# A change to a kernel

A Trainium2 kernel in raw Bass. Each change is traced through the code before it is run; then its result is given, and at the end why.

## The inputs

From the reference program:

~~~python
D_MODEL = 1024
BATCH = 1
SEQ = 256
DEPTH = 2
GRID_W = 64
CTX_LEN = 256
N_MIXERS = 3
MOD_CHUNKS = 6
NORM_EPS = 1e-6
SGU_CHUNK = 128
SGU_WIDTH = 2 * D_MODEL
SGU_GROUPS = 8
SGU_GROUP_DIM = SGU_WIDTH // SGU_GROUPS
POOL_WINDOWS = (2, 4, 8, 16)
POOL_WIDTH = D_MODEL
POOL_GROUPS = len(POOL_WINDOWS)
POOL_GROUP_DIM = POOL_WIDTH // POOL_GROUPS
HEAD_DIM = 128
N_Q_HEADS = D_MODEL // HEAD_DIM
N_KV_HEADS = 2
Q_PER_KV = N_Q_HEADS // N_KV_HEADS
AXIS_DIM = HEAD_DIM // 2
ROPE_THETA = 10000.0
ATTN_BLOCK = 128
PEER_HEADS = 8
PEER_KEYS = 128
PEER_EXPERTS = PEER_KEYS * PEER_KEYS
PEER_TOPK = 16
PEER_QDIM = 256
PEER_HALF = PEER_QDIM // 2
PEER_CHUNK = 128
kernel_name = 'hybrid_diffusion_sgu_pool_gqa_peer'
_drawn_inputs = setup_inputs
def setup_inputs(seed: int = 0) -> dict:
    key = jax.random.key(seed)
    ks = iter(jax.random.split(key, 32))
    def nrm(shape, scale):
        return jax.random.normal(next(ks), shape, jnp.float32) * scale
    d = D_MODEL
    n_sgu = len(range(0, DEPTH, N_MIXERS))
    n_pool = len(range(1, DEPTH, N_MIXERS))
    n_attn = len(range(2, DEPTH, N_MIXERS))
    qkv_w = (N_Q_HEADS + 2 * N_KV_HEADS) * HEAD_DIM
    return {
        'x': nrm((BATCH, SEQ, d), 1.0),
        'c': nrm((BATCH, d), 1.0),
        'ctx': nrm((BATCH, CTX_LEN, d), 1.0),
        'c_ctx': nrm((d,), 1.0),
        'ada_w': nrm((DEPTH, d, MOD_CHUNKS * d), 0.5 * d ** -0.5),
        'ada_b': nrm((DEPTH, MOD_CHUNKS * d), 0.02),
        'norm1_g': 1.0 + nrm((DEPTH, d), 0.05),
        'norm2_g': 1.0 + nrm((DEPTH, d), 0.05),
        'sgu_w_in': nrm((n_sgu, d, 2 * SGU_WIDTH), d ** -0.5),
        'sgu_v_gain': 1.0 + nrm((n_sgu, SGU_WIDTH), 0.05),
        'sgu_w_s': nrm((n_sgu, SGU_GROUPS, SGU_CHUNK, SGU_CHUNK), SGU_CHUNK ** -0.5),
        'sgu_b_s': 1.0 + nrm((n_sgu, SGU_GROUPS, SGU_CHUNK), 0.05),
        'sgu_w_out': nrm((n_sgu, SGU_WIDTH, d), SGU_WIDTH ** -0.5),
        'pool_w_in': nrm((n_pool, d, POOL_WIDTH), d ** -0.5),
        'pool_w_grp': nrm((n_pool, POOL_GROUPS, POOL_GROUP_DIM, POOL_GROUP_DIM), POOL_GROUP_DIM ** -0.5),
        'pool_scale': 1.0 + nrm((n_pool, POOL_WIDTH), 0.05),
        'pool_w_out': nrm((n_pool, POOL_WIDTH, d), POOL_WIDTH ** -0.5),
        'attn_w_qkv': nrm((n_attn, d, qkv_w), d ** -0.5),
        'attn_q_gain': 1.0 + nrm((n_attn, HEAD_DIM), 0.05),
        'attn_k_gain': 1.0 + nrm((n_attn, HEAD_DIM), 0.05),
        'attn_w_o': nrm((n_attn, N_Q_HEADS * HEAD_DIM, d), (N_Q_HEADS * HEAD_DIM) ** -0.5),
        'peer_w_q': nrm((DEPTH, d, PEER_HEADS * PEER_QDIM), d ** -0.5),
        'peer_k1': nrm((DEPTH, PEER_HEADS, PEER_KEYS, PEER_HALF), PEER_HALF ** -0.5),
        'peer_k2': nrm((DEPTH, PEER_HEADS, PEER_KEYS, PEER_HALF), PEER_HALF ** -0.5),
        'peer_u': nrm((DEPTH, PEER_EXPERTS, d), d ** -0.5),
        'peer_v': nrm((DEPTH, PEER_EXPERTS, d), PEER_HEADS ** -0.5),
        'final_gain': 1.0 + nrm((d,), 0.05),
    }
def setup_inputs(seed=0):
    import zlib
    import numpy as np
    out = dict(_drawn_inputs(seed))
    spreads = {}
    factors = {'norm2_g': 2.966, 'sgu_v_gain': 4.01, 'sgu_b_s': 4.168, 'pool_scale': 4.04}
    for name, (base, spread) in spreads.items():
        noise = np.random.default_rng([zlib.crc32(name.encode()), seed]).standard_normal(out[name].shape)
        drawn = base * np.exp(spread * noise) if base else spread * noise
        out[name] = __import__('jax').numpy.asarray(drawn.astype(out[name].dtype))
    for name, factor in factors.items():
        out[name] = (out[name] * factor).astype(out[name].dtype)
    return out
~~~

## The kernel

This version passes the check below. Parts that the changes do not touch are left out, as marked.

~~~python
from contextlib import ExitStack
import concourse.bass as bass
import numpy as np
from concourse import mybir
P = 128
D = 1024
KT = D // P
T = 256
TT = T // P
LAYERS = 2
CHUNKS = 6
EPS = 1e-6
SGU_W = 2048
SGU_FT = SGU_W // P
# ... lines 15 to 22 left out
RAW = 4
BANKS = 4
HALF = 512
BAND = KEYS // 2
# ... lines 27 to 32 left out
BASE = {}
TOTAL = 0
for _name, _layer, _tiles in STREAM:
    BASE[_name, _layer] = TOTAL
    TOTAL += _tiles
def build(nc, xt_d, c_d, ada_d, adab_d, n1_d, n2_d, fg_d, w_in_d, vg_d, ws_d, bs_d, w_out_d, p_in_d, p_grp_d,
# ... lines 39 to 43 left out
    stream_dram = {("w_v", 0): w_in_d[SGU_FT:2 * SGU_FT], ("w_u", 0): w_in_d[0:SGU_FT], ("w_out", 0): w_out_d,
                   ("p_in", 1): p_in_d, ("p_out", 1): p_out_d}
    for layer in range(LAYERS):
# ... lines 47 to 49 left out
    ctx = ExitStack()
    with ctx:
        def sb(name, shape, dt=fp32, at=None):
            return (at or ctx).enter_context(nc.sbuf_tensor(name, shape, dt))
        def sem(name):
            return ctx.enter_context(nc.semaphore(name))
        XT = sb("XT", [P, KT, T])
        with ExitStack() as one:
            raw = [sb(f"raw{s}", [P, KT * P], at=one) for s in range(RAW)]
        wL = [sb(f"wL{s}", [P, KT * P], f32r) for s in range(RAW)]
        wH = [sb(f"wH{s}", [P, KT * P], f32r) for s in range(RAW)]
# ... lines 61 to 64 left out
        hH, hL = hX[:, :, 0, :], hX[:, :, 1, :]
# ... lines 66 to 71 left out
        with ExitStack() as one:
            oneE = sb("oneE", [P, GRP, BAND], fp16, at=one)
            oneA0 = sb("oneA0", [P, GRP, 2, BAND], fp16, at=one)
            selK = sb("selK", [P, 2, T, 2], bf16, at=one)
        with ExitStack() as one:
            iota = sb("iota", [P, KEYS], at=one)
# ... lines 78 to 85 stand in the diff
        adab = sb("adab", [P, LAYERS * CHUNKS * KT])
        n1 = sb("n1", [P, LAYERS * KT])
        n2 = sb("n2", [P, LAYERS * KT])
        fg = sb("fg", [P, KT])
        vg = sb("vg", [P, SGU_FT])
        ps = sb("ps", [P, KT])
        csT = sb("csT", [P, KT])
        gs = sb("gs", [P, 5, KT])
        eps = sb("eps", [P, 1])
        mean_w = sb("mean_w", [P, P])
        ident = sb("ident", [P, P])
# ... lines 97 to 101 left out
        inv = sb("inv", [P, TT])
        cond = sb("cond", [P, D])
        selG = sb("selG", [P, T, 2, 2], fp16)
        with ExitStack() as mix:
            UV = sb("UV", [P, 32, T], at=mix)
# ... lines 107 to 109 left out
            sq = sb("sq", [P, KT, T], at=mix)
# ... lines 111 to 118 left out
        with ExitStack() as ad:
            ada_f = [sb(f"ada_f{x}", [P, D], at=ad) for x in range(16)]
        with ExitStack() as ad:
            sb("under_ada_m", [P, 112 * T], at=ad)
            ada_m = [sb(f"ada_m{x}", [P, D], at=ad) for x in range(4)]
# ... lines 124 to 130 left out
            S = sb("S", [P, TT, 2 * HEADS, KEYS], at=tk)
# ... lines 132 to 141 left out
            zsum = sb("zsum", [P, TT * HEADS], at=tk)
        with ExitStack() as rr:
            R = sb("R", [P, EXP_TILES, T], at=rr)
        with ExitStack() as oo:
# ... lines 146 to 152 stand in the diff
        s_keys = sem("s_keys")
        s_small = sem("s_small")
        s_const = sem("s_const")
        s_silu = sem("s_silu")
# ... lines 157 to 159 left out
        s_hl = sem("s_hl")
        s_sum = sem("s_sum")
        s_query = sem("s_query")
        s_query_sum = sem("s_query_sum")
# ... lines 164 to 170 stand in the diff
        s_l0 = sem("s_l0")
        s_l1 = sem("s_l1")
        s_low = sem("s_low")
        s_low_p = sem("s_low_p")
        s_pe = sem("s_pe")
# ... lines 176 to 182 left out
        s_rstd = sem("s_rstd")
        s_first_l = sem("s_first_l")
        s_xn = sem("s_xn")
        s_hf = sem("s_hf")
        s_hH = sem("s_hH")
        s_hin = sem("s_hin")
# ... lines 189 to 193 left out
        s_sv = sem("s_sv")
# ... lines 195 to 226 left out
        def modcol(layer, chunk, j=0, n=KT):
            at = (layer * CHUNKS + chunk) * KT + j
            return mod[:, at:at + n]
# ... lines 230 to 234 left out
        small_loads = [(n2[:, :], n2_d), (fg[:, :], fg_d), (vg[:, :], vg_d), (ps[:, :], ps_d), (bs[:, :, :], bs_d),
                       (ws[:, :, :], ws_d)]
        BIAS, SMALL = 16 * len(bias_loads), 16 * len(small_loads)
        NORMS = 2 * LAYERS + 1
        ADA_FRONT, ADA_U0, ADA_V0, ADA_U1 = 2 * KT, 5 * KT, 6 * KT, 11 * KT
# ... lines 240 to 247 stand in the diff
        QUERY_NARROW, QUERY_WIDE = 3, 13
        ACT_PER_LAYER = QUERY_NARROW + EXP_TILES
        SEARCH = BAND
        NARROW = 4
# ... lines 252 to 268 left out
        def _(sp):
            def load(src, base, i, s, first=False):
                if not first:
                    sp.wait_ge(s_pe, 4 * i + (base + s - 3))
                tile = src[s] if first else src[ds(4 * i + s, 1)]
                sp.dma_start(raw[s % RAW][:, :], tile).then_inc(s_raw[s % RAW], 16)
            def load_ada(place, m):
                sp.wait_ge(s_acc, m - len(place) + 1)
# ... lines 277 to 313 stand in the diff
                src, base = stream_dram[name, layer], BASE[name, layer]
                done = 0
                if name == "w_q":
                    for s in range(4):
                        load(src, base, 0, s)
                    if layer == 0:
                        sp.wait_ge(s_mixed, SGU_FT)
                    else:
                        sp.wait_ge(s_pooled, PG)
                    sp.wait_ge(s_raw[0], 4 * base + 16)
                    sp.dma_start(spare[:, :], src[4]).then_inc(s_raw[0], 16)
# ... lines 325 to 351 left out
            for p in range(4):
                sp.wait_ge(s_hf, p + 1)
                sp.dma_start(out_d[:, 2 * p:2 * p + 2, :], hf[:, 2 * p:2 * p + 2, :]).then_inc(s_out, 16)
            sp.wait_ge(s_out, 64)
        @block.gpsimd
        def _(pool):
            pool.memset(ident[:, :], 0.0).then_inc(s_const, 1)
            pool.memset(mean_w[:, :], 1.0 / D).then_inc(s_const, 1)
# ... lines 360 to 363 left out
            pool.affine_select(out=ident[:, :], in_=ident[:, :], compare_op=ALU.not_equal, fill=1.0, base=0,
                               pattern=[[-1, P]], channel_multiplier=1).then_inc(s_const, 1)
            def low_second(base, i, s, n=1, place=None):
# ... lines 367 to 372 stand in the diff
                    nc.gpsimd.tensor_tensor(wL[t % RAW][:, at:at + HALF], raw[t % RAW][:, at:at + HALF],
                                            wH[t % RAW][:, at:at + HALF].bitcast(fp32), ALU.subtract).then_inc(s_first_l, 1)
            def low_whole(base, i, s):
                pool.wait_ge(s_h, 4 * i + (base + s + 1))
                nc.gpsimd.tensor_tensor(wL[s % RAW][:, :], raw[s % RAW][:, :], wH[s % RAW][:, :].bitcast(fp32),
                                        ALU.subtract).then_inc(s_low_p, 1)
# ... lines 379 to 393 stand in the diff
                    pool.wait_ge(s_l1, BASE["w_q", 1] - HALVES[1])
                for t in range(16):
                    low_second(BASE["w_q", layer], 0, t, place=spare if t == 4 else None)
                with pool.Fori(0, SEARCH // 4) as i:
                    for s in range(4):
                        low_whole(end, i, s)
                if layer == 0:
                    pool.wait_ge(s_h, BASE["p_in", 1] + 3)
                    pool.wait_ge(s_acc, ADA_U1)
                    pool.dma_start(UV[:, 0:8, :], p_grp_d).then_inc(s_late, 16)
                    pool.wait_ge(s_pe, BASE["v", 0] + 116)
# ... lines 405 to 407 left out
        def _(act):
            def split_high(base, i, s, place=None):
                act.wait_ge(s_raw[s % RAW], 16 * i + (base + s) // 4 * 16 + 16)
                nc.scalar.activation(wH[s % RAW][:, :], (place or raw[s % RAW])[:, :], ACT.Copy).then_inc(s_h, 1)
            def ahead(base, i, s):
                split_high(base, i, s + 3)
# ... lines 414 to 419 left out
            def high_h(n, k):
                act.wait_ge(s_xn, KT * n + k + 1)
                nc.scalar.activation(hH[:, k, :], sq[:, k, :], ACT.Identity,
                                     bias=modcol(n // 2, 3 * (n % 2), k, 1)).then_inc(s_hH, 1)
# ... lines 424 to 430 left out
            def gated_high(f, count):
                act.wait_ge(s_gf, count)
                nc.scalar.activation(gH[:, f, :], UV[:, SGU_FT + f, :], ACT.Copy).then_inc(s_gH, 1)
# ... lines 434 to 437 left out
            for dst, src in bias_loads:
                act.dma_start(dst, src).then_inc(s_bias, 16)
            act.wait_ge(s_first, 16)
            nc.scalar.activation(csT[:, :], csT[:, :], ACT.Silu).then_inc(s_silu, 1)
            act.wait_ge(s_const, 5)
# ... lines 443 to 473 stand in the diff
                    def tokens_squared(g):
                        for c in range(TT):
                            act.wait_ge(s_bank_a, 4 + 4 * g + 2 * c + 2)
# ... lines 477 to 491 stand in the diff
                            tokens_squared(3)
                            act.wait_ge(s_ssq, 1)
                            nc.scalar.activation(vstd[:, :], ssum[:, :], ACT.Sqrt, bias=eps[:, :], scale=1.0 / SGU_W)\
                                .then_inc(s_vstd, 1)
                        ahead(W_U, t // 4, t % 4)
                        act.wait_ge(s_pe, W_U + t + 1)
                        nc.scalar.activation(UV[:, t, :], ring[t % 4][:, 0:T], ACT.Gelu).then_inc(s_bank_a, 1)
                        for f in HIGH_AT.get(t, ()):
                            gated_high(f, f + 1)
                    gated_high(14, 15)
# ... lines 502 to 507 stand in the diff
                                ahead(W_OUT, j // 2, 2 * (j % 2) + kk)
                            if j == 0 and kk:
                                warm_root()
# ... lines 511 to 515 left out
                else:
# ... lines 517 to 522 left out
                    def tile_out(j):
                        act.wait_ge(s_pe, base + j + 1)
# ... lines 525 to 639 left out
                last = BAND // 4 - 1
# ... lines 641 to 657 left out
                last = BAND // 4 - 1
# ... lines 659 to 676 left out
                for tt in range(TT):
                    nc.scalar.activation(otok[:, tt, 0:512], O[2 * tt][:, :], ACT.Copy).then_inc(s_oc_a, 1)
                act.wait_ge(s_pe, base + EXP_TILES)
                nc.scalar.activation(otok[:, 1, 512:1024], O[3][:, :], ACT.Copy).then_inc(s_oc_a, 1)
# ... lines 681 to 685 left out
        def _(dve):
            steps = [0]
            def step(ins):
                steps[0] += 1
                ins.then_inc(s_vstep, 1)
                return steps[0]
# ... lines 692 to 700 stand in the diff
                                        ALU.subtract).then_inc(s_l0, 4)
            def low_tile(base, i, s):
                dve.wait_ge(s_h, 4 * i + (base + s + 1))
                nc.vector.tensor_tensor(wL[s % RAW][:, :], raw[s % RAW][:, :], wH[s % RAW][:, :].bitcast(fp32),
                                        ALU.subtract).then_inc(s_low, 1)
            def ahead(base, i, s):
                low_first(base, i, s + 2)
            def ahead_whole(base, i, s):
                low_tile(base, i, s + 2)
# ... lines 710 to 721 stand in the diff
                last = step(nc.vector.tensor_tensor(mod[:, lo:hi], mod[:, lo:hi], adab[:, lo:hi], ALU.add))
                after(last)
                if unit is not None:
                    last = step(nc.vector.tensor_scalar(mod[:, lo:hi], mod[:, lo:hi], unit, None, ALU.mult))
                for m in norms:
                    gain = (n1, n2)[m % 2]
                    last = step(nc.vector.scalar_tensor_tensor(gs[:, m, :], modcol(m // 2, 3 * (m % 2) + 1), 1.0,
                                                               gain[:, m // 2 * KT:m // 2 * KT + KT], ALU.add, ALU.mult))
                after(last)
            def inverse_root(n):
                dve.wait_ge(s_std, TT * (n + 1))
                nc.vector.reciprocal(inv[:, :], std[:, :]).then_inc(s_inv, 1)
            def scaled(n, k):
                nc.vector.scalar_tensor_tensor(sq[:, k, :], XT[:, k, :], gs[:, n, k:k + 1], O[2][:, 0:T], ALU.mult,
                                               ALU.mult).then_inc(s_xn, 1)
            def low_h(n, k):
                dve.wait_ge(s_hH, KT * n + k + 1)
                nc.vector.scalar_tensor_tensor(hL[:, k, :], sq[:, k, :], modcol(n // 2, 3 * (n % 2), k, 1),
                                               hH[:, k, :].bitcast(fp32), ALU.add, ALU.subtract).then_inc(s_hin, 1)
            def norm(n):
                inverse_root(n)
                dve.wait_ge(s_rstd, n + 1)
                if n == NORMS - 1:
                    for k in range(KT):
                        ins = nc.vector.scalar_tensor_tensor(hf[:, k, :], XT[:, k, :], fg[:, k:k + 1], O[2][:, 0:T], ALU.mult,
# ... lines 747 to 765 left out
            def window_ready(g):
                def ends(row):
                    return row.rearrange("p (b e) -> p b e", e=PAD)[:, 0:T // PAD:T // PAD - 1, :]
                place, hi_t, lo_t = window(0), ends(window(1)), ends(window(2))
# ... lines 770 to 776 left out
                after(step(nc.vector.tensor_scalar(lo_t, ends(place), -half, 0.0, ALU.add, ALU.max)))
                after(step(nc.vector.tensor_tensor(hi_t, hi_t, lo_t, ALU.subtract)))
                step(nc.vector.reciprocal(ends(window(3 + g)), hi_t))
            nc.vector.memset(tick[:, 1:2], 0.0).then_inc(s_bank_v, 4)
# ... lines 781 to 810 stand in the diff
                if layer == 0:
                    m = ADA_FRONT
                    def gate_tile(f):
                        dve.wait_ge(s_mixed, f + 1)
                        g = f // (SGU_FT // SGU_G)
                        nc.vector.scalar_tensor_tensor(
                            hf[:, f % 8, :].rearrange("p (c t) -> p c t", c=TT),
                            O[f % 4][:, 0:T].rearrange("p (c t) -> p c t", c=TT), vg[:, f:f + 1],
                            bs[:, g:g + 1, :].to_broadcast([P, TT, P]), ALU.mult, ALU.add).then_inc(s_sv, 1)
                    def gate_by(f):
                        dve.wait_ge(s_sv, f + 1)
                        dve.wait_ge(s_bank_a, 4 + SGU_FT + f + 1)
                        nc.vector.tensor_tensor(UV[:, SGU_FT + f, :], hf[:, f % 8, :], UV[:, f, :], ALU.mult)\
                            .then_inc(s_gf, 1)
                    def gated_low(f):
                        dve.wait_ge(s_gH, f + 1)
# ... lines 827 to 834 stand in the diff
                            dve.wait_ge(s_vc, 8)
                            nc.vector.tensor_reduce(ssum[:, :], ssq[:, :].rearrange("p (c f) -> p c f", c=TT), AX.X,
                                                    ALU.add).then_inc(s_ssq, 1)
                        if t == 1:
                            dve.wait_ge(s_small, SMALL)
                            dve.wait_ge(s_vstd, 1)
                            after(step(nc.vector.reciprocal(ssum[:, :], vstd[:, :])))
                            for c in range(TT):
                                nc.vector.tensor_scalar(wsn[:, c, :], ws[:, :, :].rearrange("p g t -> p (g t)"),
                                                        ssum[:, c:c + 1], None, ALU.mult).then_inc(s_vn, 1)
# ... lines 845 to 852 left out
                        for f in LOW_AT.get(t, ()):
                            gated_low(f)
                    gate_by(14)
# ... lines 856 to 870 stand in the diff
                        dve.wait_ge(s_pe, W_OUT + 4 * (j // 2) + 3 + j % 2)
                        residual(0, 2, j, ring[j % 4]).then_inc(s_bank_v, 1)
                else:
# ... lines 874 to 879 left out
                    def pooled_low(n):
                        dve.wait_ge(s_gH, SGU_FT + n + 1)
                        f = POOL_ORDER[n]
                        nc.vector.scalar_tensor_tensor(gL[:, n, :], pool_bank(n)[:, 0:T], ps[:, f:f + 1],
                                                       gH[:, n, :].bitcast(fp32), ALU.mult, ALU.subtract).then_inc(s_gL, 1)
# ... lines 885 to 1180 left out
                dve.wait_ge(s_pe, base + EXP_TILES)
                nc.vector.tensor_copy(otok[:, 0, 512:1024], O[1][:, :]).then_inc(s_oc_v, 1)
                for j in range(KT):
                    if j % 2 == 0:
                        dve.wait_ge(s_ot, layer * 4 + j // 2 + 1)
                    residual(layer, 5, j, ring[j // 2], j % 2).then_inc(s_res, 1)
# ... lines 1187 to 1190 left out
        def _(pe):
            mm = nc.tensor.matmul
            def tile_product(base, i, s, bank, xH, xL, k0=0, first=True, last=True, pairs=None, whole=None, by_pool=None):
                if whole is not None:
                    pe.wait_ge(s_low, 4 * i + (base - WHOLE[whole] + s + 1))
# ... lines 1196 to 1202 stand in the diff
                    a, b = wH[s % RAW][:, k * P:k * P + P], wL[s % RAW][:, k * P:k * P + P]
                    mm(bank[:, 0:T], a, xH[:, k0 + k, :], start=(first and k == 0), stop=False)
                    mm(bank[:, 0:T], a, xL[:, k0 + k, :], start=False, stop=False)
                    ins = mm(bank[:, 0:T], b, xH[:, k0 + k, :], start=False, stop=(last and k == KT - 1))
                ins.then_inc(s_pe, 1)
            def first_tiles(base, n, emptied, before, count):
                def high(t, k):
                    mm(ring[t][:, 0:T], wH[t][:, k * P:k * P + P], hH[:, k, :], start=(k == 0), stop=False)
                    mm(ring[t][:, 0:T], wL[t][:, k * P:k * P + P], hH[:, k, :], start=False, stop=False)
                def low(t, k):
                    ins = mm(ring[t][:, 0:T], wH[t][:, k * P:k * P + P], hL[:, k, :], start=False, stop=(k == KT - 1))
                    if k == KT - 1:
                        ins.then_inc(s_pe, 1)
                def weights(half, tiles):
                    pe.wait_ge((s_l0, s_l1)[half], base - HALVES[base >= BASE["p_in", 1]] + tiles)
                for t in range(count):
                    pe.wait_ge(emptied, before + t + 1)
                for k in range(KT):
# ... lines 1221 to 1230 left out
                    pe.wait_ge(s_hin, KT * n + k + 1)
                    for t in range(2):
                        low(t, k)
                if count > 2:
                    weights(1, 3)
                    for k in range(4, KT):
                        high(2, k)
                        low(2, k)
            def gate_block(g, s, kk):
# ... lines 1240 to 1250 stand in the diff
                    mm(gate_bank(g, tt)[:, :], a, low, start=False, stop=False)
                if g == 0:
                    pe.wait_ge(s_hin, k + 1)
                for tt in range(TT):
                    ins = mm(gate_bank(g, tt)[:, :], hL[:, k, tt * P:tt * P + P], high, start=False, stop=(k == KT - 1))
                if kk:
                    ins.then_inc(s_pe, 1)
            def stage(name, layer, emptied, before, lo=0, hi=None, **made):
                base = BASE[name, layer]
                tiles = {n: t for n, l, t in STREAM}[name]
                with pe.Fori(lo // 4, (tiles if hi is None else hi) // 4) as i:
                    for s in range(4):
                        pe.wait_ge(emptied, 4 * i + (before + s + 1))
                        tile_product(base, i, s, ring[s], hH, hL, **made)
            def mean(n, j):
                pe.wait_ge(s_sq, KT * n + j + 1)
                for tt in range(TT):
# ... lines 1268 to 1277 stand in the diff
                for _ in range(n):
                    mm((ring[3] if bank is None else bank)[:, 0:P], mean_w[:, :], ident[:, :], start=True, stop=True)
            def mix_tile(f):
                if f == 0:
                    pe.wait_ge(s_vn, TT)
                if f >= 4:
                    pe.wait_ge(s_sv, f - 3)
                for c in range(TT):
                    ins = mm(O[f % 4][:, c * P:c * P + P], vtok[:, c, f * P:f * P + P],
                             wsn[:, c, f // (SGU_FT // SGU_G) * P:f // (SGU_FT // SGU_G) * P + P], start=True, stop=True)
                ins.then_inc(s_mixed, 1)
            def group_product(n):
# ... lines 1290 to 1296 left out
                for kk in range(2):
                    at, k = (2 * f + kk) * P, f // 2 * 2 + kk
                    ins = mm(pool_bank(n)[:, 0:T], wg[:, at:at + P], vtok[:, 0, k * T:k * T + T],
                             start=(kk == 0), stop=(kk == 1))
                ins.then_inc(s_pg, 1)
            def scores(layer, j):
# ... lines 1303 to 1309 left out
                for tt in range(TT):
                    ins = mm(score_bank(b, tt)[:, j % 4 * P:j % 4 * P + P], UV[:, j, tt * P:tt * P + P],
                             keys[:, j % 2, j // 2, :], start=True, stop=True)
                    if j % 4 == 3:
                        ins.then_inc(s_sc, 1)
# ... lines 1315 to 1321 stand in the diff
            keep_clock(6)
# ... lines 1323 to 1337 stand in the diff
                        for f in MIX_AT.get(t, ()):
                            mix_tile(f)
                    for t in range(2 * KT):
                        i, s = t // 4, t % 4
                        j, kk = 2 * i + s % 2, s // 2
# ... lines 1343 to 1350 left out
                        if t == 13:
                            pe.wait_ge(s_sv, SGU_FT)
                else:
# ... lines 1354 to 1356 left out
                    def out_blocks(j, lo, hi):
                        for k in range(lo, hi):
# ... lines 1359 to 1365 left out
                            ins = mm(ring[j % 4][:, 0:T], b, gH[:, k, :], start=False, stop=(k == KT - 1))
# ... lines 1367 to 1389 left out
                    for j in range(2, KT):
                        pe.wait_ge(s_bank_v, 2 * KT + j + 1)
                        tile_product(BASE["p_out", 1], j // 4, j % 4, ring[j % 4], gH, gL)
                        mean(3, j - 2)
                if layer == 0:
# ... lines 1395 to 1400 stand in the diff
                spread(n)
                keep_clock(5)
                before = ACT_EVACS + ACT_PER_LAYER * layer + QUERY_NARROW
# ... lines 1404 to 1408 left out
                def query_product(i, s):
                    base, bank = BASE["w_q", layer], ring[s]
                    for k in range(KT):
                        if k % 4 == 0:
                            pe.wait_ge((s_l0, s_l1)[k // 4], base - HALVES[layer] + 4 * i + s + 1)
                        mm(bank[:, :], wH[s][:, k * P:k * P + P], hX[:, k, :, :].rearrange("p two t -> p (two t)"),
                           start=(k == 0), stop=False)
                        ins = mm(bank[:, 0:T], wL[s][:, k * P:k * P + P], hH[:, k, :], start=False, stop=(k == KT - 1))
                    ins.then_inc(s_pe, 1)
                first_tiles(BASE["w_q", layer], n, s_bank_a, before - QUERY_NARROW, QUERY_NARROW)
# ... lines 1419 to 1426 left out
                def grids(i, x, band):
                    pe.wait_ge(s_one, 2 * i + ((2 * layer + band) * NGRP + x + 1))
                    for t in range(GRP):
                        grid = (O, ring)[band][x][:, t * BAND:(t + 1) * BAND]
                        for part in range(2):
                            ins = mm(grid, oneB[x][:, t, :], oneA[x][:, t, part, :], start=(part == 0), stop=(part == 1))
                    ins.then_inc(s_grid, 1)
                def wide_product(base, i, s, bank, lows, made):
                    pe.wait_ge(lows, 4 * i + (base - made + s + 1))
                    for k in range(KT):
                        mm(bank[:, :], wH[s][:, k * P:k * P + P], hX[:, k, :, :].rearrange("p two t -> p (two t)"),
                           start=(k == 0), stop=False)
                        ins = mm(bank[:, 0:T], wL[s][:, k * P:k * P + P], hH[:, k, :], start=False, stop=(k == KT - 1))
# ... lines 1440 to 1451 left out
                for a in range(3):
                    for tt in range(TT):
                        ins = nc.tensor.transpose(O[a][:, tt * P:tt * P + P], sel[:, a, tt, :], ident[:, :])
# ... lines 1455 to 1473 left out
                def values(i, s, first=False, last=False):
                    pe.wait_ge(s_gL2, 4 * i + (layer * EXP_TILES + s + 1))
                    pe.wait_ge(s_low, 4 * i + (base - WHOLE[layer] + s + 1))
                    for half in range(2):
                        high = wH[s][:, half * HALF:half * HALF + HALF]
                        low = wL[s][:, half * HALF:half * HALF + HALF]
                        for tt in range(TT):
# ... lines 1481 to 1485 left out
                            ins = mm(o[:, :], b, high, start=False, stop=last)
# ... lines 1487 to 1508 left out
                for j in range(KT):
# ... lines 1510 to 1514 left out
                    for tt in range(TT):
                        ins = nc.tensor.transpose(ring[j // 2][:, (j % 2) * T + tt * P:(j % 2) * T + tt * P + P],
                                                  otok[:, tt, j * P:j * P + P], ident[:, :])
                    if j % 2:
                        ins.then_inc(s_ot, 1)
# ... lines 1520 to 1526 left out
def tiles_of(w, n_in):
    n = w.shape[-1]
    w = w.reshape(n_in, KT, P, n // P, P).transpose(3, 0, 2, 1, 4)
    return np.ascontiguousarray(w.reshape(n // P * n_in, P, KT * P))
def kernel(**inputs):
    import concourse.bacc as bacc
    from concourse.bass_utils import run_bass_kernel_spmd
# ... lines 1534 to 1540 stand in the diff
        "ada": np.ascontiguousarray(a["ada_w"].reshape(LAYERS, D, CHUNKS, KT, P).transpose(0, 2, 3, 4, 1)
                                    .reshape(LAYERS * CHUNKS * KT, P, D)),
        "adab": cols(a["ada_b"]),
        "n1": cols(a["norm1_g"]),
# ... lines 1545 to 1557 left out
        "w_q": np.stack([tiles_of(a["peer_w_q"][i], 1) for i in range(LAYERS)]),
# ... lines 1559 to 1571 left out
~~~

## The check

Each version is built for the chip and then run in the instruction-level simulator with its race detector on. The run must end, and the outputs must be finite and agree with the reference within bounds. A version can fail by a data race, a semaphore race, a deadlock, NaN or inf, wrong values, a read of memory that it has not written, or a refusal by the build. The simulator fills memory that was never written with NaN and refuses most reads of bytes that still belong to an earlier tile. The race detector takes semaphore waits and drains, with what follows from them, as order. Queue order serves between TensorE's matmuls and transposes, except in the row-tile case below; on another engine it does not order a compute instruction's write after an earlier compute instruction's read, whatever the distance. It also counts as data races, when nothing orders them, two engines on one PSUM bank and 32-partition quadrant, reads included; two matmuls from different row tiles of one tiling mode into one bank and quadrant; and two Pool instructions in which different Q7 cores both read or both write the same 16 partitions, the cores being counted from each operand's start partition. A wait on an engine's compute instruction covers its earlier compute instructions. Most reads of SBUF or PSUM bytes last written under another tensor's name are refused, padding included.

## Change 1, to the kernel above

~~~diff
--- before.py
+++ after.py
@@ -78,8 +78,6 @@
         shared = sb("shared", [P, 5 * T])
         with ExitStack() as one:
             gate_rest = sb("gate_rest", [P, T], at=one)
-        with ExitStack() as one:
-            rows = sb("rows", [P, T], at=one)
         oneA = [oneA0, sb("oneA1", [P, GRP, 2, BAND], fp16)]
         iota_b = sb("iota_b", [P, KEYS], bf16)
         mod = sb("mod", [P, LAYERS * CHUNKS * KT])
@@ -146,7 +144,9 @@
             sb("under_otok", [P, 88 * T], at=oo)
             otok = sb("otok", [P, TT, D], at=oo)
         ring = [ctx.enter_context(nc.psum_tensor(f"ring{b}", [P, 512], fp32)) for b in range(BANKS)]
-        O = [ctx.enter_context(nc.psum_tensor(f"O{b}", [P, 512], fp32)) for b in range(4)]
+        O = [ctx.enter_context(nc.psum_tensor(f"O{b}", [P, 512], fp32)) for b in range(2)]
+        O23 = ctx.enter_context(nc.psum_tensor("O23", [P, D], fp32))
+        O += [O23[:, 0:HALF], O23[:, HALF:]]
         s_first = sem("s_first")
         s_bias = sem("s_bias")
         s_x = sem("s_x")
@@ -164,7 +164,7 @@
         s_acc = sem("s_acc")
         s_row = sem("s_row")
         s_cond = sem("s_cond")
-        s_rows = sem("s_rows")
+        s_filled = sem("s_filled")
         s_shift = sem("s_shift")
         s_raw = [sem(f"s_raw{x}") for x in range(RAW)]
         s_h = sem("s_h")
@@ -240,8 +240,9 @@
         ADA_U = (ADA_U0, ADA_U1)
         ADA_END = 12 * KT
         ADA_SLOTS = tuple(s for s in range(12) if s % 3 < 2)
-        ADA_TILES = 12
-        FRONT_P = (0, 1, 3)
+        OUT_ADA = (1, 1, 1, 1, 2, 1, 2, 1, 1, 1, 1, 1, 1, 1, 0, 0)
+        BLOCK_GROUPS = 3
+        BLOCK_TILES = 4 * BLOCK_GROUPS
         V_LO, V_HI = BAND, 124
         W_V, W_U, W_OUT = BASE["w_v", 0], BASE["w_u", 0], BASE["w_out", 0]
         ACT_EVACS = 32
@@ -277,37 +278,41 @@
                 sp.dma_start(place[m % len(place)][:, :], ada_d[m]).then_inc(s_ada[m % 4], 16)
             def load_front(n):
                 sp.dma_start(ada_f[n][:, :], ada_d[n // 2 + (KT, 0)[n % 2]]).then_inc(s_front[n], 16)
+            def load_gate(t):
+                load(stream_dram["w_v", 0], 0, t // 4, t % 4, first=(t < 4))
             def load_ada_v(x, k):
                 sp.wait_ge(s_acc, KT * x + (ADA_V0 + k - 3))
                 sp.dma_start(ada_v[k % 4][:, :], ada_d[ds(KT * x + (ADA_V0 + k), 1)]).then_inc(s_ada[k % 4], 16)
             sp.dma_start(csT[:, :], c_d).then_inc(s_first, 16)
             sp.dma_start(XT[:, :, :], xt_d).then_inc(s_x, 16)
             for g in range(4):
-                for n in range(4):
-                    if (g, n) == (0, 0):
-                        load(stream_dram["w_v", 0], 0, 0, 0, first=True)
-                    load_front(4 * g + n)
-                    if g and n == 1:
-                        load(stream_dram["w_v", 0], 0, g, 0)
-                        load(stream_dram["w_v", 0], 0, g, 1)
-                    if g == 0 and n == 1:
-                        load(stream_dram["w_v", 0], 0, 0, 1, first=True)
-                for t in (2, 3):
-                    load(stream_dram["w_v", 0], 0, g, t, first=(g == 0))
+                if g == 0:
+                    load(stream_dram["w_v", 0], 0, 0, 0, first=True)
+                load_front(4 * g)
+                load_front(4 * g + 1)
+                if g == 0:
+                    load(stream_dram["w_v", 0], 0, 0, 1, first=True)
+                else:
+                    load_gate(3 * g)
+                    load_gate(3 * g + 1)
+                load_front(4 * g + 2)
+                load_front(4 * g + 3)
+                load_gate(3 * g + 2)
+            for t in range(BLOCK_TILES, 16):
+                load_gate(t)
+            for dst, src in small_loads:
+                sp.dma_start(dst, src).then_inc(s_small, 16)
             m = ADA_FRONT
             for t in range(16):
                 load(stream_dram["w_u", 0], W_U, t // 4, t % 4)
-                if t == 0:
-                    for dst, src in small_loads:
-                        sp.dma_start(dst, src).then_inc(s_small, 16)
-                if t < ADA_TILES:
+                if t < 8 or t > 11:
                     load_ada(ada_m, m)
                     m += 1
             sp.dma_start(keys[:, 0], k1_d[0]).then_inc(s_keys, 16)
             sp.dma_start(keys[:, 1], k2_d[0]).then_inc(s_keys, 16)
             for t in range(16):
                 load(stream_dram["w_out", 0], W_OUT, t // 4, t % 4)
-                if t < ADA_TILES:
+                if t < 12:
                     load_ada(ada_m, m)
                     m += 1
             for name, layer, tiles in STREAM[3:]:
@@ -367,6 +372,9 @@
                 pool.wait_ge(s_h, 4 * i + (base + s + 1))
                 nc.gpsimd.tensor_tensor(wL[s % RAW][:, HALF:], (place or raw[s % RAW])[:, HALF:],
                                         wH[s % RAW][:, HALF:].bitcast(fp32), ALU.subtract).then_inc(s_l1, n)
+            def low_out(i, s, n=1):
+                pool.wait_ge(s_h, 4 * i + (W_OUT + s + 1))
+                nc.gpsimd.tensor_tensor(wL[s][:, :], raw[s][:, :], wH[s][:, :].bitcast(fp32), ALU.subtract).then_inc(s_l1, n)
             def front_low(t):
                 pool.wait_ge(s_h, t + 1)
                 for at in (0, HALF):
@@ -379,15 +387,14 @@
             for layer in range(LAYERS):
                 base, end = (0, BASE["p_in", 1])[layer], BASE["u", layer]
                 if layer == 0:
-                    for g in range(4):
-                        for s in FRONT_P:
-                            front_low(4 * g + s)
-                    low_second(W_U, 0, 0, W_U + 1)
+                    for t in range(BLOCK_TILES):
+                        front_low(t)
+                    low_out(0, 0, W_OUT + 1)
                     for s in range(1, 4):
-                        low_second(W_U, 0, s)
-                    with pool.Fori(W_U // 4 + 1, (BASE["w_q", 0] - base) // 4) as i:
+                        low_out(0, s)
+                    with pool.Fori(1, 4) as i:
                         for s in range(4):
-                            low_second(base, i, s)
+                            low_out(i, s)
                 else:
                     for s in range(4):
                         low_second(base, 0, s)
@@ -443,31 +450,28 @@
             warm_root()
             for x in range(2):
                 act.wait_ge(s_row, x + 1)
-                nc.scalar.activation(cond[:, x * HALF:x * HALF + HALF], ring[x][:, :], ACT.Copy).then_inc(s_cond, 1)
+                nc.scalar.activation(cond[:, x * HALF:x * HALF + HALF], O[2 + x][:, :], ACT.Copy).then_inc(s_cond, 1)
             act.wait_ge(s_x, 16)
             for j in range(KT):
                 square(j)
             root(0)
             split_high(W_V, 0, 0)
-            act.wait_ge(s_rstd, 1)
-            nc.scalar.activation(rows[:, :], O[2][:, 0:T], ACT.Copy).then_inc(s_rows, 1)
             def front_h(k):
-                act.wait_ge(s_shift, k + 1)
-                high_h(0, k)
+                act.wait_ge(s_xn, k + 1)
+                nc.scalar.activation(hH[:, k, :], sq[:, k, :], ACT.Copy).then_inc(s_hH, 1)
             for g in range(4):
                 front_h(2 * g)
                 if g:
-                    split_high(W_V, g, 0)
-                split_high(W_V, g, 1)
+                    split_high(W_V, 0, 3 * g)
+                split_high(W_V, 0, 3 * g + 1)
                 front_h(2 * g + 1)
-                split_high(W_V, g, 2)
-                split_high(W_V, g, 3)
+                split_high(W_V, 0, 3 * g + 2)
                 if g == 2:
                     warm()
             for layer in range(LAYERS):
                 if layer == 0:
                     def tokens_out(g):
-                        act.wait_ge(s_pe, W_V + 12 + g + 1)
+                        act.wait_ge(s_pe, (10, 11, 12, 16)[g])
                         for c in range(TT):
                             nc.scalar.activation(vtok[:, c, g * HALF:g * HALF + HALF], gate_bank(g, c)[:, :], ACT.Gelu)\
                                 .then_inc(s_bank_a, 2)
@@ -477,15 +481,16 @@
                             nc.scalar.activation((sq, hf)[c][:, 2 * g:2 * g + 2, :].rearrange("p a b -> p (a b)"),
                                                  vtok[:, c, g * HALF:g * HALF + HALF], ACT.Square,
                                                  accum_out=ssq[:, 4 * c + g:4 * c + g + 1]).then_inc(s_vc, 1)
+                    split_high(W_V, 3, 0)
                     tokens_out(0)
-                    split_high(W_U, 0, 0)
-                    tokens_squared(0)
+                    split_high(W_V, 3, 1)
                     tokens_out(1)
-                    split_high(W_U, 0, 1)
-                    tokens_squared(1)
+                    split_high(W_V, 3, 2)
                     tokens_out(2)
-                    split_high(W_U, 0, 2)
-                    tokens_squared(2)
+                    split_high(W_V, 3, 3)
+                    for g in range(3):
+                        tokens_squared(g)
+                        split_high(W_U, 0, g)
                     tokens_out(3)
                     for t in range(16):
                         if t == 0:
@@ -502,6 +507,9 @@
                     ahead(W_OUT, 0, 0)
                     gated_high(15, 16)
                     act.wait_ge(s_small, SMALL)
+                    act.wait_ge(s_sv, SGU_FT)
+                    for x in range(2):
+                        nc.scalar.activation(O[2 + x][:, :], cond[:, x * HALF:x * HALF + HALF], ACT.Copy).then_inc(s_filled, 1)
                     for j in range(KT):
                         for kk in range(2):
                             if 0 < 2 * j + kk < 15:
@@ -692,9 +700,13 @@
             def after(n):
                 dve.wait_ge(s_vstep, n)
             def low_first(base, i, s, n=1, place=None):
+                width = D if base < W_OUT and base + 4 * i + s < W_OUT else HALF
                 dve.wait_ge(s_h, 4 * i + (base + s + 1))
-                nc.vector.tensor_tensor(wL[s % RAW][:, 0:HALF], (place or raw[s % RAW])[:, 0:HALF],
-                                        wH[s % RAW][:, 0:HALF].bitcast(fp32), ALU.subtract).then_inc(s_l0, n)
+                nc.vector.tensor_tensor(wL[s % RAW][:, 0:width], (place or raw[s % RAW])[:, 0:width],
+                                        wH[s % RAW][:, 0:width].bitcast(fp32), ALU.subtract).then_inc(s_l0, n)
+            def front_rest(k):
+                dve.wait_ge(s_hH, k + 1)
+                nc.vector.tensor_tensor(hL[:, k, :], sq[:, k, :], hH[:, k, :].bitcast(fp32), ALU.subtract).then_inc(s_hin, 1)
             def front_low(t):
                 dve.wait_ge(s_h, t + 1)
                 nc.vector.tensor_tensor(wL[t % RAW][:, :], raw[t % RAW][:, :], wH[t % RAW][:, :].bitcast(fp32),
@@ -710,12 +722,16 @@
             def add_ada(tile, at):
                 nc.vector.scalar_tensor_tensor(tile[:, :], tile[:, :], 1.0, cond[:, :], ALU.mult, ALU.mult,
                                                accum_out=mod[:, at:at + 1]).then_inc(s_acc, 1)
+            def add_ada_psum(tile, at):
+                both = O23[:, :]
+                nc.vector.scalar_tensor_tensor(tile[:, :], tile[:, :], 1.0, both, ALU.mult, ALU.mult,
+                                               accum_out=mod[:, at:at + 1]).then_inc(s_acc, 1)
             def ada_front(n):
                 dve.wait_ge(s_front[n], 16)
-                add_ada(ada_f[n], n // 2 + (KT, 0)[n % 2])
-            def ada_tile(place, m):
+                add_ada_psum(ada_f[n], n // 2 + (KT, 0)[n % 2])
+            def ada_tile(place, m, psum=False):
                 dve.wait_ge(s_ada[m % 4], 16 * ((m - ADA_FRONT) // 4 + 1))
-                add_ada(place[m % len(place)], m)
+                (add_ada_psum if psum else add_ada)(place[m % len(place)], m)
             def modulations(lo_chunk, hi_chunk, norms, unit=None):
                 lo, hi = lo_chunk * KT, hi_chunk * KT
                 dve.wait_ge(s_acc, hi)
@@ -781,30 +797,30 @@
             nc.vector.memset(tick[:, 2:3], 0.0).then_inc(s_bank_a, 4)
             dve.wait_ge(s_bias, BIAS)
             after(step(nc.vector.tensor_scalar(adab[:, KT:2 * KT], adab[:, KT:2 * KT], 1.0, None, ALU.add)))
-            dve.wait_ge(s_cond, 2)
-            dve.wait_ge(s_x, 16)
+            dve.wait_ge(s_row, 2)
             for k in range(KT):
                 ada_front(2 * k)
                 if k == 0:
                     inverse_root(0)
                 else:
-                    low_h(0, k - 1)
-                    if k % 2 == 0:
-                        front_low(2 * k - 2)
+                    front_rest(k - 1)
                 dve.wait_ge(s_acc, 2 * k + 1)
-                scale = step(nc.vector.scalar_tensor_tensor(gs[:, 0, k:k + 1], modcol(0, 1, k, 1), adab[:, KT + k:KT + k + 1],
-                                                            n1[:, k:k + 1], ALU.add, ALU.mult))
+                step(nc.vector.scalar_tensor_tensor(gs[:, 0, k:k + 1], modcol(0, 1, k, 1), adab[:, KT + k:KT + k + 1],
+                                                    n1[:, k:k + 1], ALU.add, ALU.mult))
                 ada_front(2 * k + 1)
                 if k == 0:
-                    dve.wait_ge(s_rows, 1)
-                after(scale)
-                nc.vector.scalar_tensor_tensor(sq[:, k, :], XT[:, k, :], gs[:, 0, k:k + 1], rows[:, :], ALU.mult,
-                                               ALU.mult).then_inc(s_xn, 1)
+                    dve.wait_ge(s_x, 16)
+                    dve.wait_ge(s_rstd, 1)
+                    for j in range(KT):
+                        last = step(nc.vector.tensor_tensor(sq[:, j, :], XT[:, j, :], ring[3][:, 0:T], ALU.mult))
+                    after(last)
                 dve.wait_ge(s_acc, 2 * k + 2)
-                nc.vector.tensor_tensor(modcol(0, 0, k, 1), modcol(0, 0, k, 1), adab[:, k:k + 1], ALU.add)\
-                    .then_inc(s_shift, 1)
-            low_h(0, KT - 1)
-            front_low(14)
+                after(step(nc.vector.tensor_tensor(modcol(0, 0, k, 1), modcol(0, 0, k, 1), adab[:, k:k + 1], ALU.add)))
+                nc.vector.tensor_scalar(sq[:, k, :], sq[:, k, :], gs[:, 0, k:k + 1], modcol(0, 0, k, 1), ALU.mult, ALU.add)\
+                    .then_inc(s_xn, 1)
+            front_rest(KT - 1)
+            for t in range(BLOCK_TILES, 16):
+                front_low(t)
             low_first(W_U, 0, 0)
             low_first(W_U, 0, 1)
             for layer in range(LAYERS):
@@ -827,8 +843,9 @@
                         nc.vector.tensor_tensor(gL[:, f, :], UV[:, SGU_FT + f, :], gH[:, f, :].bitcast(fp32),
                                                 ALU.subtract).then_inc(s_gL, 1)
                     for t in range(16):
-                        ahead(W_U, t // 4, t % 4)
-                        if t < ADA_TILES:
+                        if t < 14:
+                            ahead(W_U, t // 4, t % 4)
+                        if t < 8:
                             ada_tile(ada_m, m)
                             m += 1
                         if t == 0:
@@ -856,15 +873,15 @@
                     gated_low(12)
                     gate_by(15)
                     gated_low(13)
-                    ahead(W_OUT, 0, 0)
                     gated_low(14)
                     gated_low(15)
+                    dve.wait_ge(s_filled, 2)
                     for j in range(KT):
                         for s in range(2):
-                            if j or s:
-                                ahead(W_OUT, j // 2, 2 * (j % 2) + s)
-                            if 2 * j + s < ADA_TILES:
-                                ada_tile(ada_m, m)
+                            if j == KT - 1:
+                                low_first(BASE["w_q", 0], 0, s, 17 if s == 0 else 1)
+                            for _ in range(OUT_ADA[2 * j + s]):
+                                ada_tile(ada_m, m, psum=True)
                                 m += 1
                         if j == KT - 1:
                             modulations(3, 5, (1,))
@@ -1196,7 +1213,9 @@
                 if by_pool is not None:
                     pe.wait_ge(s_low_p, 4 * i + (base - BY_POOL[by_pool] + s + 1))
                 for k in range(KT):
-                    if whole is None and by_pool is None and k % 4 == 0:
+                    if base == W_OUT and k == 0:
+                        pe.wait_ge(s_l1, 4 * i + (base + s + 1))
+                    elif whole is None and by_pool is None and base != W_OUT and k % 4 == 0 and (k == 0 or base > W_OUT):
                         pe.wait_ge((s_l0, s_l1)[k // 4], 4 * i + (base - HALVES[base >= BASE["p_in", 1]] + s + 1))
                     if pairs and k % 2 == 0:
                         pe.wait_ge(pairs[0], pairs[1] + pairs[2] * (k // 2 + 1))
@@ -1240,11 +1259,13 @@
                 k = 2 * s + kk
                 if g == 0:
                     pe.wait_ge(s_hH, k + 1)
-                if g in FRONT_P:
-                    pe.wait_ge(s_first_l, 2 * (len(FRONT_P) * s + FRONT_P.index(g)) + kk + 1)
+                n = BLOCK_GROUPS * s + g if g < BLOCK_GROUPS else BLOCK_TILES + s
+                if g < BLOCK_GROUPS:
+                    pe.wait_ge(s_first_l, 2 * n + kk + 1)
                 elif kk == 0:
                     pe.wait_ge(s_l0, 4 * s + 4)
-                high, low = wH[g][:, kk * HALF:kk * HALF + HALF], wL[g][:, kk * HALF:kk * HALF + HALF]
+                high = wH[n % RAW][:, kk * HALF:kk * HALF + HALF]
+                low = wL[n % RAW][:, kk * HALF:kk * HALF + HALF]
                 for tt in range(TT):
                     a = hH[:, k, tt * P:tt * P + P]
                     mm(gate_bank(g, tt)[:, :], a, high, start=(k == 0), stop=False)
@@ -1268,10 +1289,10 @@
                     ins = mm(O[tt][:, 0:P], sq[:, j, tt * P:tt * P + P], mean_w[:, :], start=(j == 0), stop=(j == KT - 1))
                     if j == KT - 1:
                         ins.then_inc(s_ms, 1)
-            def spread(n):
+            def spread(n, bank=None):
                 pe.wait_ge(s_inv, n + 1)
                 for tt in range(TT):
-                    ins = mm(O[2][:, tt * P:tt * P + P], inv[:, tt:tt + 1].to_broadcast([P, P]), ident[:, :],
+                    ins = mm((O[2] if bank is None else bank)[:, tt * P:tt * P + P], inv[:, tt:tt + 1].to_broadcast([P, P]), ident[:, :],
                              start=True, stop=True)
                 ins.then_inc(s_rstd, 1)
             def keep_clock(n, bank=None):
@@ -1315,7 +1336,7 @@
             pe.wait_ge(s_const, 5)
             pe.wait_ge(s_silu, 1)
             for k in range(KT):
-                ins = mm(ring[k // 4][:, k % 4 * P:k % 4 * P + P], csT[:, k:k + 1].to_broadcast([P, P]), ident[:, :],
+                ins = mm(O[2 + k // 4][:, k % 4 * P:k % 4 * P + P], csT[:, k:k + 1].to_broadcast([P, P]), ident[:, :],
                          start=True, stop=True)
                 if k % 4 == 3:
                     ins.then_inc(s_row, 1)
@@ -1323,15 +1344,24 @@
             for j in range(KT):
                 mean(0, j)
             keep_clock(6)
-            spread(0)
-            keep_clock(6)
-            pe.wait_ge(s_cond, 2)
-            pe.wait_ge(s_rows, 1)
+            spread(0, ring[3])
+            keep_clock(8, ring[2])
             for layer in range(LAYERS):
                 if layer == 0:
                     for s in range(4):
-                        for g, kk in ((0, 0), (1, 0), (0, 1), (1, 1), (2, 0), (2, 1), (3, 0), (3, 1)):
-                            gate_block(g, s, kk)
+                        gate_block(0, s, 0)
+                        if s == 0:
+                            pe.wait_ge(s_xn, 1)
+                        gate_block(1, s, 0)
+                        gate_block(0, s, 1)
+                        gate_block(1, s, 1)
+                        gate_block(2, s, 0)
+                        gate_block(2, s, 1)
+                    pe.wait_ge(s_acc, ADA_FRONT)
+                    pe.wait_ge(s_cond, 2)
+                    for s in range(4):
+                        gate_block(3, s, 0)
+                        gate_block(3, s, 1)
                     for t in range(16):
                         pe.wait_ge(s_bank_a, (6, 8, 10, 12)[t] if t < 4 else 16 + t + 1)
                         tile_product(W_U, t // 4, t % 4, ring[t % 4], hH, hL)
@@ -1395,6 +1425,8 @@
                     pe.wait_ge(s_keys, 32)
                 n = 2 * layer + 1
                 mean(n, KT - 2)
+                if layer == 0:
+                    pe.wait_ge(s_acc, ADA_U0)
                 keep_clock(4, O[3])
                 mean(n, KT - 1)
                 keep_clock(4, O[3])
@@ -1534,7 +1566,8 @@
     a = {k: np.asarray(v) for k, v in inputs.items()}
     def cols(w):
         return np.ascontiguousarray(w.reshape(-1, P).T)
-    w_gate = a["sgu_w_in"][0][:, SGU_W:].reshape(4, 2, P, 4, HALF).transpose(0, 3, 2, 1, 4).reshape(SGU_FT, P, KT * P)
+    w_gate = a["sgu_w_in"][0][:, SGU_W:].reshape(4, 2, P, 4, HALF).transpose(0, 3, 2, 1, 4)
+    w_gate = np.concatenate([w_gate[:, 0:3].reshape(12, P, KT * P), w_gate[:, 3].reshape(4, P, KT * P)])
     arrays = {
         "xt": np.ascontiguousarray(a["x"][0].reshape(T, KT, P).transpose(2, 1, 0)),
         "c": cols(a["c"]),
~~~

### Trace

1. Hunks in order.
- `rows` is dropped from SBUF.
- PSUM: `O` keeps 2 banks, and `O23` [128, 1024] fp32 adds two; `O[2]` and `O[3]` are its halves.
- `s_rows` is replaced by `s_filled`.
- Constants: `OUT_ADA`, `BLOCK_GROUPS` = 3, `BLOCK_TILES` = 12.
- SP: new order of `w_v` tiles, `small_loads` earlier, `load_ada` in `w_u` for `t < 8 or t > 11`.
- Pool: `low_out` on whole `w_out` tiles; `front_low` for 12 tiles.
- ACT: `cond` is copied from `O[2 + x]`; `front_h` is a Copy; splits are reordered; `O[2 + x]` is refilled from `cond`.
- DVE: `low_first` gets a width; `front_rest` is new; `add_ada_psum` reads `O23`; the front loop starts on `s_row`; 8 ada tiles run in the u loop and 16 in the out loop.
- PE: the row goes to `O[2]`, `O[3]`; `spread(0, ring[3])`; new gate order; waits on `s_acc` and `s_cond`.
- Host: `w_gate` is repacked.

2. Space and legality. PSUM holds ring 4 + O 2 + O23 2 = 8 banks of 2 KiB, which is all of it. SBUF shrinks or stays. `add_ada_psum` has `tile` in SBUF and `both` in PSUM, one PSUM tensor input, which VectorE may take (the Trainium skill, "PSUM — Partial Sum Buffer", allows at most one). Each matmul still targets one 512-column half. Closed.

3. Host packing. `w_gate` is first [s, g, P, 2, HALF]. Groups 0 to 2 give tiles 3s+g, and group 3 gives 12+s. PE uses `n = BLOCK_GROUPS * s + g` or `BLOCK_TILES + s`. These agree: s=0,g=0 is 0; s=2,g=1 is 7; s=3,g=3 is 15. Slots are n % 4. SP loads `3 * g`, `3 * g + 1`, `3 * g + 2`, then 12 to 15: each tile once, in order. Closed.

4. First use of `O23`. PE writes the row in 8 matmuls; `ins.then_inc(s_row, 1)` at k=3 and k=7. ACT then runs:
`act.wait_ge(s_row, x + 1)` and `nc.scalar.activation(cond[...], O[2 + x][:, :], ACT.Copy).then_inc(s_cond, 1)`. This reads both banks on all 128 partitions.
DVE runs `dve.wait_ge(s_row, 2)`, then `ada_front(0)`: `dve.wait_ge(s_front[n], 16)` and `add_ada_psum(ada_f[0], KT)`, whose `both = O23[:, :]` reads the same two banks. Does anything order the ACT reads against the DVE read?
- The removed `dve.wait_ge(s_cond, 2)` was the wait that placed ACT's copies before DVE.
- `s_front[0]` comes from an SP DMA with no wait before it. `s_bias` comes from DMAs that ACT queues before Silu.
- `inverse_root(0)` waits on `s_std`, which ACT raises after the cond copies, but it stands after `ada_front(0)` and so does not cover that read.
- In the other direction ACT waits on `s_row` before its copies, not on `s_acc`.
So ACT reading `O[3]` (released by `s_row` = 2) and DVE reading `O23` (released by the same value) are unordered. Both only read, but the check counts two engines on one bank and quadrant, reads included. The page "PSUM — Partial Sum Buffer" likewise reports ScalarE-read with VectorE-read as a collision. This is a fault; the remaining places follow.

5. `ring[3]` in the front. `spread(0, ring[3])` raises `s_rstd`; DVE waits `s_rstd` 1 before the eight `sq` products. PE's next `keep_clock(8, ring[2])` uses another bank. The `pe.wait_ge(s_xn, 1)` before `gate_block(1, 0, 0)` covers DVE's reads of `ring[3]`, since `s_xn` 1 follows them on DVE. The body of `gate_bank` is left out. The write of `sq` over data that `mean(0)` read follows `s_inv`/`s_rstd`, which PE raises after the means. Closed on the printed lines.

6. Group 3 banks. Before group 3, PE waits `s_acc` 16 and `s_cond` 2, so the matmuls come after both readers of `O23`. That orders writer against readers, and does nothing for reader against reader in step 4.

7. Ada counts. SP loads 12 in `w_u` (m = 16 to 27) and 12 in `w_out` (28 to 39). DVE consumes 8 in the u loop (16 to 23). `OUT_ADA` sums to 16 (24 to 39). Totals agree at 40. Do the slot waits allow progress?
- In `w_u` at t = 15, m = 27 waits `s_acc` >= 24, which DVE reaches.
- In `w_out` at t = 0, SP loads tile 0, then `load_ada` with m = 28 waits `s_acc` >= 28 - 4 + 1 = 25.
- The 25th accumulation is in DVE's out loop, behind `dve.wait_ge(s_filled, 2)`.
- `s_filled` is raised by ACT after its u loop. At t = 14 that loop has `ahead(W_U, 3, 2)`, that is `split_high(W_U, 3, 5)`, waiting `s_raw[1]` >= 48 + (16+5)//4·16 + 16 = 144, the ninth load of slot 1. Four are `w_v`, four are `w_u`, so the ninth is `w_out` tile 1.
- SP issues that tile only after `load_ada` of m = 28.
The ring is SP on `s_acc` 25, DVE on `s_filled` 2, ACT on `s_raw[1]` 144. In the old code DVE had reached 28 by the end of its u loop, so it did not close. Lines 845 to 852 of the DVE loop are left out, but an ada tile there would break the total of 40. This is a second fault, a hang, met late in the u stage.

8. Refill. ACT waits `s_sv` SGU_FT before writing `O[2]`, `O[3]`, so DVE's `gate_tile` reads are over, and PE's `mix_tile` writes precede those. DVE waits `s_filled` 2. PE's `keep_clock(4, O[3])` follows `s_acc` 40. Closed.

9. `w_out` lows. Pool's first `low_out` adds W_OUT + 1 = 33, each later tile 1; PE waits `4 * i + (base + s + 1)`, 33 for tile 0 and 48 for tile 15. DVE's `s_l0` stops at 32 when the u loop ends with t < 14, and `low_first(BASE["w_q", 0], 0, 0, 17)` jumps to 49 = 48 + 1. Consistent.

10. Weighing. Two faults stand. The unordered ACT and DVE reads of the `O23` banks come at the very start, before any gate matmul, and no wait on any path separates them. The SP/DVE/ACT ring of waits stops the run much later, around ACT's t = 14. A detector that follows semaphore order meets the bank conflict first. The hang would be the result only if that read against read went unreported. The forecast is a data race, on the PSUM banks of `O23`.

Verdict before the run: it fails with a data race (chance of passing: 3 in 100).

### Result

The version failed with a data race.

~~~text
PsumBankConflict: PSUM bank conflict (core 0): DVE READ(O23) and the earlier Activation READ(O23) both use PSUM bank 6, partitions 0-31, and nothing orders them: the earlier instruction is Activation instruction #5 and engine DVE is only synchronized with Activation instructions through #3.
Prior Instruction I-1360 : ACT Activation wait:S[s_row]>=1 out=[dt.float32@cond_set:[[1024, 128], [1, 512]]] in=[dt.float32@O23_set:[[1024, 128], [1, 512]], 0, 1, 0] func=ActivationFunctionType.Copy  update:S[s_cond]++1
Current Instruction I-3552 : DVE TensorScalarPtr wait:S[s_front0]>=16 out=[dt.float32@ada_f0_set:[[1024, 128], [1, 1024]], dt.float32@mod_set+8:[[96, 128], [1, 1]]] in=[dt.float32@ada_f0_set:[[1024, 128], [1, 1024]], 1, dt.float32@O23_set:[[1024, 128], [1, 1024]]] op0=AluOpType.mult reverse0=False op1=AluOpType.mult reverse1=False apply_transpose=False is_tensor_scalar_addr=False is_scalar_tensor_tensor=True is_tensor_tensor_scan=False negate_second_output=False  update:S[s_acc]++1
  Fil
~~~

## Trying a fix

Step 4 found it: the prior instruction is ACT's `O[2]` copy (`s_row` 1, raising `s_cond`), the current one `ada_front(0)`; DVE follows Activation only through #3, not #5. DVE must wait for `s_cond` 2. Step 7's ring also needs `w_out` tiles 1 to 3 before `load_ada` 28.

~~~diff
--- before.py
+++ after.py
@@ -313,5 +313,5 @@
             for t in range(16):
                 load(stream_dram["w_out", 0], W_OUT, t // 4, t % 4)
-                if t < 12:
+                if t > 3:
                     load_ada(ada_m, m)
                     m += 1
@@ -798,5 +798,5 @@
             dve.wait_ge(s_bias, BIAS)
             after(step(nc.vector.tensor_scalar(adab[:, KT:2 * KT], adab[:, KT:2 * KT], 1.0, None, ALU.add)))
-            dve.wait_ge(s_row, 2)
+            dve.wait_ge(s_cond, 2)
             for k in range(KT):
                 ada_front(2 * k)
~~~

`s_cond` 2 follows both copies and, through them, both row writes, so one wait orders `O23`. With `t > 3` SP still issues 12 ada loads; tile 28 + t - 4 waits `s_acc` 21 + t, and ACT gets `w_out` tiles 1 to 3 before `s_filled`. DVE needs tiles 28 to 30 before residual 2, and SP needs only `s_pe` 35 for them. Left-out PE waits or another hidden fault remain the risk. Chance of passing: 80 in 100.

The patched version passed the check.

The run confirms that the patched version passes the whole check; it was not run on a chip. The wait on `s_cond` cures the read against read, giving up only the overlap of DVE's first `O23` read with ACT's copies. The `t > 3` edit opens the ring of step 7 by recount, starting those ada loads four tiles later; no run tested it alone. The progress that this recount assumes rests partly on left-out lines of the DVE and PE loops.

## Why change 1 failed

The deciding rule is that accesses by two engines to one bank and quadrant conflict when nothing orders them, reads included. The check states it, and so does the PSUM page of the Trainium skill. Before the change DVE waited for `s_cond` 2 and read `cond` from SBUF.

Step 7's fault has its own rule: a load that waits on a consumer's count must not stand, in SP's order, before a load that the consumer needs, through ACT, to reach that count.

A chip can be harmed: that page measured ScalarE reads against VectorE reads of one bank and quadrant raising `PSUM_COLLISION` and mostly returning wrong data when they overlap. Whether these two overlap depends, among other things, on when the `ada_f[0]` load lands.

The trace in hindsight. The forecast was right, and step 4 decided it by asking what orders ACT's copies against DVE's first `O23` read. The message shows the x = 0 copy; step 4 spelled out the `O[3]` pair, which has the same gap.
Step 5 is false in "`s_inv`/`s_rstd`, which PE raises": DVE's reciprocal raises `s_inv`; PE raises only `s_rstd`.
Step 7's ring recounts: m = 28 needs `s_acc` 25, DVE stops at 24 before `s_filled`, and ACT needs `s_raw[1]` 144, the ninth load. The failing version did not run that far, so no message shows the hang. The patched version lacks this ring, since `if t > 3:` loads tiles 0 to 4 of `w_out` before m = 28.
Steps 5 and 6 lean on the left-out `gate_bank`, step 9 on the left-out `HALVES`.

To carry over. When a change makes a second engine read a PSUM bank directly instead of its SBUF copy, check that a wait orders it against the engine making that copy, since two engines' unordered reads of one bank and quadrant conflict. When loads and their consumers move between loops, recount the loader's back-pressure wait against the consumer's new gate.
